# A change to a kernel

A Trainium2 kernel in Tile. Each change is traced through the code before it is run; then its result is given, and at the end why.

## The inputs

From the reference program:

~~~python
D_MODEL = 2048
BATCH = 1
SEQ = 512
DEPTH = 1
MEM_LEN = 256
MIX_W = D_MODEL
LRU_W = MIX_W // 4
LRU_BLOCKS = 4
LRU_CONV = 4
LRU_C = 8.0
ML_W = 3 * MIX_W // 8
ML_HEADS = 4
ML_DH = ML_W // ML_HEADS
ML_QKV_BLOCK = 4
ML_CONV = 4
ML_CHUNK = 128
MO_W = MIX_W - LRU_W - ML_W
MO_HEADS = 6
MO_DH = MO_W // MO_HEADS
MOBA_BLOCK = 256
MOBA_TOPK = 3
MOBA_Q_CHUNK = 16
XA_HEADS = 4
XA_DH = 128
XA_W = XA_HEADS * XA_DH
RMS_EPS = 1e-6
LN_EPS = 1e-5
NEG_INF = -1e30
SPLIT_SIZES = (LRU_W, LRU_W, ML_W, ML_W, ML_W, ML_HEADS, ML_HEADS, MO_W, MO_W, MO_W, MO_W)
IN_COLS = sum(SPLIT_SIZES)
SPLIT_POINTS = tuple(int(v) for v in np.cumsum(SPLIT_SIZES)[:-1])
N_MEM = 256
EPS = 1e-6
NEG = -1e30
POOL_WINDOWS = (2, 4, 8, 16)
POOL_GROUPS = 4
POOL_GW = D_MODEL // 8
POOL_W = POOL_GROUPS * POOL_GW
SWA_CONFIGS = ((128, 1), (512, 4), (2048, 16))
SWA_GROUPS = 3
SWA_HPG = 4
SWA_HEADS = SWA_GROUPS * SWA_HPG
HEAD_DIM = 128
SWA_QKV = SWA_HEADS * HEAD_DIM
BLK = 128
GLA_HEADS = 4
def setup_inputs(seed=0):
    out = dict(first_inputs(seed))
    for name, value in second_inputs(seed + 1).items():
        if name != "x":
            out[name + "_2"] = value
    return out
def setup_inputs(seed=0):
    import zlib
    import numpy as np
    out = dict(_drawn_inputs(seed))
    spreads = {}
    factors = {'lru_ba': 8.0,
     'lru_bx': 8.0,
     'ml_conv_b': 3.846,
     'ml_bi': 8.0,
     'ml_norm_g': 5.972,
     'xa_norm_g': 8.0,
     'mem_norm_g': 8.0,
     'g_mem_2': 8.0,
     'pool_scale_2': 21.849,
     'w_alpha_2': 4.757,
     'b_alpha_2': 8.0,
     'g_gla_2': 8.0,
     'w_br_swa_2': 3.183}
    for name, (base, spread) in spreads.items():
        noise = np.random.default_rng([zlib.crc32(name.encode()), seed]).standard_normal(out[name].shape)
        drawn = base * np.exp(spread * noise) if base else spread * noise
        out[name] = jnp.asarray(drawn.astype(out[name].dtype))
    for name, factor in factors.items():
        out[name] = (out[name] * factor).astype(out[name].dtype)
    return out
~~~

## The kernel

This version passes the check below. Parts that the changes do not touch are left out, as marked.

~~~python
from contextlib import ExitStack
import concourse.bass as bass
import concourse.tile as tile
from concourse import mybir
from concourse.masks import make_identity
from concourse._compat import with_exitstack
F32 = mybir.dt.float32
F32R = mybir.dt.float32r
I32 = mybir.dt.int32
AF = mybir.ActivationFunctionType
ALU = mybir.AluOpType
AX = mybir.AxisListType
P = 128
T = 512
D = 2048
KD = 16
BIG = 1e30
ML_H = 4
ML_DH = 192
MO_H = 6
SWA_HPG = 4
MO_SLOPES = [2.0 ** (-2.0 * (i + 1)) for i in range(4)] + [2.0 ** (-1.0), 2.0 ** (-3.0)]
SWA_SLOPES = [2.0 ** (-8.0 * (i + 1) / 12.0) for i in range(12)]
ISQ128 = 128.0 ** -0.5
PAR = {}
# ... lines 26 to 32 left out
NPAR = _n
@with_exitstack
def kernel_body(ctx: ExitStack, tc: tile.TileContext, I: dict, out: bass.AP, dbg=None):
    nc = tc.nc
    dbg = dbg or {}
    cst = ctx.enter_context(tc.tile_pool(name="cst", bufs=1))
    wp = ctx.enter_context(tc.tile_pool(name="wp", bufs=2))
    hs = ctx.enter_context(tc.tile_pool(name="hs", bufs=1))
    io = ctx.enter_context(tc.tile_pool(name="io", bufs=2))
    dr = ctx.enter_context(tc.tile_pool(name="dr", bufs=1, space=bass.MemoryType.DRAM))
    lin = ctx.enter_context(tc.tile_pool(name="lin", bufs=3, space=bass.MemoryType.PSUM))
    mx = ctx.enter_context(tc.tile_pool(name="mx", bufs=3, space=bass.MemoryType.PSUM))
    tp = ctx.enter_context(tc.tile_pool(name="tp", bufs=2, space=bass.MemoryType.PSUM))
    LD = nc.sync
    ST = nc.sync
    def mxp():
        return mx.tile([P, T], F32, tag="mx", name="mx")
    def tpp():
        return tp.tile([P, T], F32, tag="tp", name="tp")
    ident = cst.tile([P, P], F32, name="ident")
    make_identity(nc, ident)
    ones = cst.tile([P, P], F32, name="ones")
    nc.vector.memset(ones, 1.0)
    par = cst.tile([P, NPAR], F32, name="par")
    LD.dma_start(par, I["cpar"])
    def pc(name, j=0, n=1):
        o = PAR[name][0] + j
        return par[:, o:o + n]
    hpar = cst.tile([P, 96], F32, name="hpar")
    HPO = {}
# ... lines 63 to 68 left out
    gg = cst.tile([P, KD], F32, name="gg")
    nc.vector.tensor_tensor(gg, pc("fin_g", 0, KD), pc("pre_g", 0, KD), op=ALU.mult)
    def hc(name, j):
        return hpar[:, HPO[name] + j:HPO[name] + j + 1]
    dm = cst.tile([P, T], F32, name="dm")
    nc.gpsimd.iota(dm, pattern=[[1, T]], base=-384, channel_multiplier=-1, allow_small_or_imprecise_dtypes=True)
    dw = cst.tile([P, 256], F32, name="dw")
# ... lines 76 to 79 left out
    d32 = cst.tile([P, P], F32, name="d32")
# ... lines 81 to 84 left out
    def reset_mask(pool, tag, parts, chunk, bufs=1):
        t = pool.tile([P, T], F32, tag=tag, name=f"r{chunk}", bufs=bufs)[:parts]
        nc.gpsimd.memset(t, 1.0)
        nc.gpsimd.memset(t.rearrange("p (a b) -> p a b", b=chunk)[:, :, 0:1], 0.0)
        return t
    def split_tiles():
        return (wp.tile([P, 1024], F32R, tag="whi", name="whi", bufs=2),
                wp.tile([P, 1024], F32R, tag="wlo", name="wlo", bufs=2))
    def split_w(src, n):
        hi, lo = split_tiles()
        split_to(hi[:, :n], lo[:, :n], src)
        return hi, lo
    def load_w(src):
        raw = wp.tile([P, 2048], F32, tag="raw", name="raw", bufs=3)
        LD.dma_start(raw[:, :src.shape[1]], src)
        return raw
    def split_to(hi, lo, src):
        nc.scalar.copy(hi, src)
        nc.vector.tensor_tensor(lo, src, hi.bitcast(F32), op=ALU.subtract)
    class Plain:
        def __init__(self, tiles, per=4):
            self.t, self.per = tiles, per
        def hi(self, kt):
            return self.t[kt // self.per][:, 0, kt % self.per]
        def lo(self, kt):
            return self.t[kt // self.per][:, 1, kt % self.per]
    def slot(i, shape, dt=F32, name="sl"):
        return hs.tile(shape, dt, tag=f"s{i}", name=f"{name}{i}")
    def plain(slots):
        return Plain([slot(i, [P, 2, 4, T], F32R, "h") if isinstance(i, int) else i for i in slots])
    def mm3(ps, whi, wlo, H, kt, first, last):
        nc.tensor.matmul(ps, whi, H.hi(kt), start=first, stop=False)
        nc.tensor.matmul(ps, whi, H.lo(kt), start=False, stop=False)
        nc.tensor.matmul(ps, wlo, H.hi(kt), start=False, stop=last)
    def linp():
        return lin.tile([P, T], F32, tag="lin", name="lin")
    def proj_T(units, nk, H, evac):
        ct = 0
        ps = None
        for u in units:
            raw = load_w(u)
            for hf in range(2):
                whi, wlo = split_w(raw[:, hf * 1024:(hf + 1) * 1024], 1024)
                for b in range(8):
                    kt = (hf * 8 + b) % nk
                    if kt == 0:
                        ps = linp()
                    s = slice(b * P, (b + 1) * P)
                    mm3(ps, whi[:, s], wlo[:, s], H, kt, kt == 0, kt == nk - 1)
                    if kt == nk - 1:
                        evac(ct, ps)
                        ct += 1
    def proj_K(units, H, k0, nk, evac):
        for ct in range(units.shape[0]):
# ... lines 139 to 141 left out
            while i < nk:
                n = min(nk - i, (nk + 1) // 2 if nk > 8 else nk)
                whi, wlo = split_w(raw[:, i * P:(i + n) * P], n * P)
                for b in range(n):
                    s = slice(b * P, (b + 1) * P)
                    mm3(ps, whi[:, s], wlo[:, s], H, k0 + i + b, i + b == 0, i + b == nk - 1)
                i += n
            evac(ct, ps)
    SM = ("M2", "M4", "M3", "M5", "M1", "M7", "M6")
    HSRC = {"M2": ("c", "d", ALU.add), "M4": ("d",), "M5": ("a", "b", ALU.add), "M3": ("a",),
            "M1": ("a", "d", ALU.add), "M7": ("b", "d", ALU.subtract), "M6": ("c", "a", ALU.subtract)}
    WSRC = {"M2": ("11",), "M4": ("21", "11", ALU.subtract), "M5": ("22",), "M3": ("12", "22", ALU.subtract),
            "M1": ("11", "22", ALU.add), "M7": ("21", "22", ALU.add), "M6": ("11", "12", ALU.add)}
    MDST = {"M1": (("11", 1.0), ("22", 1.0)), "M2": (("21", 1.0), ("22", -1.0)), "M3": (("12", 1.0), ("22", 1.0)),
            "M4": (("11", 1.0), ("21", 1.0)), "M5": (("11", -1.0), ("12", 1.0)), "M6": (("22", 1.0),), "M7": (("11", 1.0),)}
    class Combos:
        def __init__(self):
            self.t = {m: slot(i, [P, 2, 8, 256], F32R, "c") for i, m in enumerate(SM)}
        def fill(self, xs, m, buf):
            src = HSRC[m]
            for kg in range(2):
                h1, h2 = xs[kg], xs[kg + 2]
                part = {"a": h1[:, :, :256], "c": h1[:, :, 256:], "b": h2[:, :, :256], "d": h2[:, :, 256:]}
                ks = slice(4 * kg, 4 * kg + 4)
                hi, lo = self.t[m][:, 0, ks], self.t[m][:, 1, ks]
                if len(src) == 1:
                    v = part[src[0]]
                else:
                    v = buf(m, kg)
                    eng = nc.gpsimd if m in ("M1", "M7") and kg else nc.vector
                    eng.tensor_tensor(v, part[src[0]], part[src[1]], op=src[2])
                split_to(hi, lo, v)
        def put(self, k, h1, h2, buf):
            part = {"a": h1[:, :256], "c": h1[:, 256:], "b": h2[:, :256], "d": h2[:, 256:]}
            jobs = []
            for m in SM:
                src = HSRC[m]
                hi, lo = self.t[m][:, 0, k], self.t[m][:, 1, k]
                v = part[src[0]]
                if len(src) > 1:
                    v = buf()
                    nc.gpsimd.tensor_tensor(v, part[src[0]], part[src[1]], op=src[2])
                jobs.append((hi, lo, v))
            return jobs
        @staticmethod
        def scale(xs, g, rb):
            for j in range(4):
                for kg in (0, 2, 1, 3):
                    x, gc = xs[kg][:, j], g(4 * kg + j)
                    if j < 2:
                        nc.vector.scalar_tensor_tensor(x, x, gc, rb, op0=ALU.mult, op1=ALU.mult)
                    else:
                        nc.scalar.activation(x, x, AF.Copy, scale=gc)
                        eng = nc.gpsimd if kg else nc.vector
                        eng.tensor_tensor(x, x, rb, op=ALU.mult)
    def proj_S(units, C, fns, lead=None):
        for pr in range(0, len(units), 2):
            r1, r2 = load_w(units[pr]), load_w(units[pr + 1])
            part = {"11": r1[:, :1024], "21": r1[:, 1024:], "12": r2[:, :1024], "22": r2[:, 1024:]}
            ct = [io.tile([P, T], F32, tag="ev", name="ev", bufs=4) for _ in range(2)]
            cc = {f"{t + 1}{j + 1}": fns[pr + j].half(ct[j], t) for j in range(2) for t in range(2)}
            seen = set()
            f1, f2 = fns[pr].src, fns[pr + 1].src
            for m in SM:
                if lead:
                    lead(m)
                src = WSRC[m]
                whi, wlo = split_tiles()
                if len(src) == 1:
                    v = part[src[0]]
                else:
                    v = wp.tile([P, 1024], F32, tag="ws", name="ws")
                    nc.gpsimd.tensor_tensor(v, part[src[0]], part[src[1]], op=src[2])
                split_to(whi, wlo, v)
                ps = linp()[:, :256]
                h = C.t[m]
                for k in range(8):
                    s = slice(k * P, (k + 1) * P)
                    nc.tensor.matmul(ps, whi[:, s], h[:, 0, k], start=(k == 0), stop=False)
                    nc.tensor.matmul(ps, whi[:, s], h[:, 1, k], start=False, stop=False)
                    nc.tensor.matmul(ps, wlo[:, s], h[:, 0, k], start=False, stop=(k == 7))
                p1, p2 = f1(ps), f2(ps)
                for o, sg in MDST[m]:
                    dst, p = cc[o], p1 if o in ("11", "21") else p2
                    if o not in seen:
                        seen.add(o)
                        nc.scalar.activation(dst, p, AF.Copy, scale=sg)
                    else:
                        nc.vector.tensor_tensor(dst, dst, p, op=ALU.add if sg > 0 else ALU.subtract)
            for j in range(2):
                fns[pr + j].finish(ct[j])
    def narrow(raw, n, C, scratch):
        def pack(src, nm):
            t = scratch(nm, [P, 8, 2 * n], F32R)
            split_to(t[:, :, :n], t[:, :, n:], src)
            return t
        w1, w2 = raw[:, 0:8], raw[:, 8:16]
        df = scratch(4, [P, 2, 8, n], F32)
        nc.vector.tensor_tensor(df[:, 0], w1, w2, op=ALU.subtract)
        nc.vector.tensor_tensor(df[:, 1], w2, w1, op=ALU.subtract)
        ps = linp()
        for t, terms in enumerate((((df[:, 0], "M3"), (w2, "M5")), ((w1, "M2"), (df[:, 1], "M4")))):
            i = 0
            for src, m in terms:
                pk = pack(src, 2 * t + i // 16)
                for k in range(8):
                    for q in range(2):
                        nc.tensor.matmul(ps[:2 * n, t * 256:(t + 1) * 256], pk[:, k], C.t[m][:, q, k],
                                         start=(i == 0), stop=(i == 31))
                        i += 1
        return ps[:2 * n]
    def sub(units, a, b):
        return [units[i] for i in range(a, b)]
    scr = {}
    def spill(name, src, view=None):
        d = dr.tile([src.shape[0], T], F32, tag=name, name=name)
        scr[name] = d
        ST.dma_start(d, src)
        if name in dbg:
            nc.gpsimd.dma_start(dbg[name], src)
    def ev_tile():
        return io.tile([P, T], F32, tag="ev", name="ev", bufs=4)
    flip = [0]
    def copy_any(dst, src):
        flip[0] ^= 1
        if flip[0]:
            nc.scalar.copy(dst, src)
        else:
            nc.vector.tensor_copy(dst, src)
    rr = None
    def rescale(t):
        if rr is not None:
            nc.vector.tensor_tensor(t, t, rr, op=ALU.mult)
    def rescale_perm(t, perm):
        if rr is not None:
            tv = t if perm is None else t.rearrange("p (c l) -> p c l", c=perm)
            rv = rr if perm is None else rr.rearrange("p (l c) -> p c l", c=perm)
            nc.vector.tensor_tensor(tv, tv, rv, op=ALU.mult)
    class Raw:
        def __init__(self, name, perm=None):
            self.name, self.perm = name, perm
        def half(self, t, i):
            if self.perm is None:
                return t[:, i * 256:(i + 1) * 256]
            n = 256 // self.perm
            return t.rearrange("p (c l) -> p c l", c=self.perm)[:, :, i * n:(i + 1) * n]
        def src(self, ps):
            return ps if self.perm is None else ps.rearrange("p (l c) -> p c l", c=self.perm)
        def finish(self, t):
            rescale_perm(t, self.perm)
            spill(self.name, t)
    class Silu2(Raw):
        def finish(self, t):
            rescale(t)
            th = io.tile([P, T], F32, tag="th", name="th")
            nc.scalar.activation(th, t, AF.Tanh, scale=0.5)
            nc.vector.scalar_tensor_tensor(t, th, 1.0, t, op0=ALU.add, op1=ALU.mult)
            spill(self.name, t)
    class Tanh(Raw):
        def __init__(self, name, bias):
            super().__init__(name)
            self.bias = bias
        def finish(self, t):
            rescale(t)
            nc.scalar.activation(t, t, AF.Tanh, scale=0.5, bias=self.bias)
            spill(self.name, t)
    def ld_stage(src, n=T):
        t = io.tile([P, T], F32, tag="st", name="st")
        LD.dma_start(t[:, :n], src)
        return t
    def ld_mix(src, parts=P):
        t = mp.tile([P, T], F32, tag="mst", name="mst", bufs=2)[:parts]
        LD.dma_start(t, src)
        return t
    def y_tile():
        return mp.tile([P, T], F32, tag="yo", name="yo", bufs=2)
    class Sq:
        def __init__(self, pool, n=T, tag="acc", bufs=2, eng=None):
            self.n, self.c, self.late = n, 0, None
            self.eng = [eng] if eng else [nc.vector, nc.gpsimd]
            self.a = [pool.tile([P, T], F32, tag=tag, name="acc", bufs=bufs)[:, :n] for _ in self.eng]
        def flush(self):
            if self.late:
                k, q = self.late
                self.eng[k].tensor_tensor(self.a[k], self.a[k], q, op=ALU.add)
                self.late = None
        def add(self, src, scale=1.0, eng=None, late=False):
            self.flush()
            k = self.c % len(self.eng)
            if self.c < len(self.eng):
                nc.scalar.activation(self.a[k], src, AF.Square, scale=scale)
            else:
                q = io.tile([P, T], F32, tag="th", name="sq")[:, :self.n]
                if eng:
                    eng.tensor_tensor(q, src, src, op=ALU.mult)
                else:
                    nc.scalar.activation(q, src, AF.Square, scale=scale)
                self.late = k, q
                if not late:
                    self.flush()
            self.c += 1
        def mean_sq(self, dst_ps, col):
            self.flush()
            m = len(self.a)
            for i in range(self.n // P):
                for k in range(m):
                    nc.tensor.matmul(dst_ps[:, col + i:col + i + 1], self.a[k][:, i * P:(i + 1) * P], ones[:, 0:1],
                                     start=(k == 0), stop=(k == m - 1))
    def rsqrt(r, x, t, n, scale, bias):
        nc.vector.tensor_scalar(t, x, scale, bias, op0=ALU.mult, op1=ALU.add)
        nc.scalar.activation(r, t, AF.Sqrt)
        nc.vector.reciprocal(r, r)
        nc.vector.scalar_tensor_tensor(t, t, -0.5, r, op0=ALU.mult, op1=ALU.mult)
        nc.vector.tensor_tensor(t, t, r, op=ALU.mult)
        nc.vector.scalar_tensor_tensor(r, t, 1.5, r, op0=ALU.add, op1=ALU.mult)
    def rstd_of(ms_ps, col, nt):
        r = io.tile([P, 8], F32, tag="rst", name="rst", bufs=4)
        rsqrt(r[:, 4:4 + nt], ms_ps[:, col:col + nt], r[:, :nt], nt, 1.0 / D, 1e-6)
        return r[:, 4:4 + nt]
    def bcast_cols(cols, nt, pool, tag, bufs=1):
        pb = mxp()
        for i in range(nt):
            dg = io.tile([P, P], F32, tag="dg", name="dg", bufs=2)
            nc.vector.tensor_scalar_mul(dg, ident, cols[:, i:i + 1])
            nc.tensor.matmul(pb[:, i * P:(i + 1) * P], ones, dg, start=True, stop=True)
        rb = pool.tile([P, nt * P], F32, tag=tag, name="rb", bufs=bufs)
        nc.scalar.copy(rb, pb[:, :nt * P])
        return rb
    def load_H(H, names):
        for kt, nm in enumerate(names):
            s = ld_stage(scr[nm])
            split_to(H.hi(kt), H.lo(kt), s)
    class MemKV:
        def __init__(self, src, g, wk_units, wv_units, pre):
            self.src, self.g, self.units, self.pre = src, g, (wk_units, wv_units), pre
            self.d = [dr.tile([P, 1024], F32, tag=f"{pre}{k}", name=f"{pre}{k}") for k in range(2)]
        def unit(self, kind, u, pv, buf):
            if kind == 0 and u == 0:
                self.sq = Sq(io, 256, "ev", 4)
# ... lines 381 to 403 left out
        def finish(self, kind, pv):
            if kind == 0:
                ms = tpp()
                self.sq.mean_sq(ms, 0)
                self.rs = cst.tile([P, 2], F32, tag="mrs", name="mrs")
                nc.vector.tensor_copy(self.rs, rstd_of(ms, 0, 2))
            d = self.d[kind]
            for r in range(2):
                t = io.tile([P, T], F32, tag="th", name="kvt")
                nc.scalar.activation(t, pv[r], AF.Copy, scale=self.rs[:, r:r + 1])
                if kind == 0:
                    pt = tpp()
                    for h in range(4):
                        nc.tensor.transpose(pt[:, h * P:(h + 1) * P], t[:, h * P:(h + 1) * P], ident)
                    nc.scalar.copy(t, pt)
                    ST.dma_start(d.rearrange("p (h b) -> p h b", h=4)[:, :, r * P:(r + 1) * P], t.rearrange("p (h b) -> p h b", h=4))
                else:
                    ST.dma_start(d[:, r * T:(r + 1) * T], t)
        def part(self, kind, buf, ps=linp):
            pv = [ps() for _ in range(2)]
            for u in range(4):
                self.unit(kind, u, pv, buf)
            self.finish(kind, pv)
    def ld_kv(pool, kv):
        kT = pool.tile([P, 4, 256], F32, tag="x4a", name="akT")
        LD.dma_start(kT.rearrange("p a b -> p (a b)"), kv[0])
        vN = [ld_stage(kv[1][:, r * T:(r + 1) * T]) for r in range(2)]
        return kT, vN
    S0 = ExitStack()
    kp_ = S0.enter_context(tc.tile_pool(name="kp0", bufs=1))
    xs = [kp_.tile([P, 4, T], F32, name=f"xc{i}") for i in range(2)]
    xl = slot(6, [P, 8, T], name="xl")
    xs += [xl[:, 0:4], xl[:, 4:8]]
    cs = slot(5, [P, 4, 4, 256], name="cs")
    def cs_buf(m, kg):
        if m in ("M7", "M6"):
            return kp_.tile([P, 4, 256], F32, tag="cs", name="cs")
        return cs[:, (2 if m == "M5" else 0) + kg]
    sq = Sq(io, T, "ev", 4)
    for i in range(8):
        j = 2 * (i % 2)
        LD.dma_start(xs[i // 2][:, j:j + 2], I["xT"][:, 2 * i:2 * i + 2])
        for k in range(2):
            sq.add(xs[i // 2][:, j + k], eng=nc.vector if i % 2 and k else None)
    ms = tpp()
    sq.mean_sq(ms, 0)
    rb = bcast_cols(rstd_of(ms, 0, 4), 4, io, "ev", 4)
    C = Combos()
    C.scale(xs, lambda kt: pc("mix_g", kt), rb)
    mkv = MemKV(I["memT"], "mem_g", I["xa_wk"], I["xa_wv"], "xkv")
    mkv.part(0, lambda i, dt: kp_.tile([P, T], dt, tag="kv", name="kv"))
    wl1 = I["w_in"]
    proj_S(sub(wl1, 0, 2), C, [Raw("mo_q0"), Raw("mo_k0")], lambda m: C.fill(xs, m, cs_buf))
    S0.close()
    PA = ExitStack()
    mp = PA.enter_context(tc.tile_pool(name="mp", bufs=1))
    def log1p_exp_neg_abs(u, a, z):
        nc.vector.scalar_tensor_tensor(a, z, -1.0, z, op0=ALU.mult, op1=ALU.max)
        nc.scalar.activation(a, a, AF.Exp, scale=-1.0)
        nc.vector.tensor_scalar_add(u, a, 1.0)
        nc.vector.scalar_tensor_tensor(a, u, -1.0, a, op0=ALU.add, op1=ALU.subtract)
        nc.scalar.activation(u, u, AF.Ln)
        nc.vector.tensor_tensor(u, u, a, op=ALU.subtract)
    XW = T + 3
    def mtile(tag, shape=None, name=None, bufs=1):
        return mp.tile(shape or [P, XW], F32, tag=tag, name=name or tag, bufs=bufs)
    def mlstm_gates():
        row = lambda tag: mtile(tag)[0:4, :T]
        ig, z, lf, b, e, tmp = (row(t) for t in ("oq", "ok", "ovN", "opT", "osc0", "osc1"))
        M = cst.tile([P, T], F32, tag="rr", name="mM")[0:4]
        gb = mp.tile([4, 2], F32, name="gb")
        LD.dma_start(gb, I["ml_b"])
        for j, (t, o) in enumerate(((ig, 0), (z, 4))):
            lo = ld_mix(scr["ml_if"][8 + o:12 + o], 4)
            LD.dma_start(t, scr["ml_if"][o:o + 4])
            nc.vector.scalar_tensor_tensor(t, t, gb[:, j:j + 1], lo, op0=ALU.add, op1=ALU.add)
# ... lines 480 to 485 left out
        mprev = mp.tile([4, 8], F32, name="mprev")
# ... lines 487 to 498 left out
        nc.scalar.activation(emm, emm, AF.Exp, scale=-1.0)
        ct = tpp()
# ... lines 501 to 506 left out
        col = mp.tile([P, 4, 4, 4], F32, name="mcol")
        colf = col.rearrange("p c q h -> p (c q h)")
        nc.vector.tensor_copy(colf[:, 0:60], ct[:, 0:60])
        wk = mp.tile([P, 3, 4], F32, name="mwk")
        nc.vector.tensor_scalar_mul(wk, col[:, 0:3, 3, :], float(ML_DH) ** -0.5)
        so = tpp()
        sd = mp.tile([4, 3, 4], F32, name="msd")
# ... lines 514 to 516 left out
        sold = mp.tile([P, 3, 4], F32, name="msold")
        nc.vector.tensor_copy(sold.rearrange("p c h -> p (c h)"), so[:, 0:12])
        return dict(col=col, wk=wk, sold=sold, M=M)
    def to_N(src, dst):
        pt = tpp()
        for c in range(4):
            nc.tensor.transpose(pt[:, c * P:(c + 1) * P], src[:, c * P:(c + 1) * P], ident)
        nc.scalar.copy(dst, pt)
        return dst.rearrange("p (a b) -> p a b", a=4)
    def moba_head(h):
# ... lines 527 to 531 left out
        for i in range(4):
# ... lines 533 to 537 left out
            m = mp.tile([P, 4], F32, tag="om", name="om", bufs=2)
# ... lines 539 to 554 left out
    for h in range(MO_H):
# ... lines 556 to 560 left out
        else:
            graw = mtile("ok", [P, KD, 8])
            LD.dma_start(graw, I["w_if"])
            gps = narrow(graw, 8, C, lambda i, sh, dt: mp.tile(sh, dt, tag=("osc0", "osc1", "opT", "ovN", "oq")[i], name="nw"))
# ... lines 565 to 567 left out
            G = mlstm_gates()
    proj_S(sub(wl1, 24, 32), C, [Raw(f"lru_x{j}") for j in range(4)] + [Silu2(f"lru_z{j}") for j in range(4)])
    moba_head(MO_H - 1)
    lc = mp.tile([P, 3, 4], F32, name="lc")
# ... lines 572 to 577 left out
        wa, wx = mtile("bdm", [P, P]), mtile("cmask", [P, P])
# ... lines 579 to 592 left out
        nc.scalar.activation(tr, pr, AF.Tanh, scale=0.5, bias=hc("lru_ba", g))
        nc.scalar.activation(ti, pi, AF.Tanh, scale=0.5, bias=hc("lru_bx", g))
        nc.scalar.activation(a, tr, AF.Exp, scale=lc[:, 0, g:g + 1], bias=lc[:, 0, g:g + 1])
        nc.scalar.activation(tr, tr, AF.Tanh, scale=lc[:, 1, g:g + 1], bias=lc[:, 1, g:g + 1])
# ... lines 597 to 601 left out
        nc.scalar.activation(r, r, AF.Exp, scale=-0.5)
# ... lines 603 to 618 left out
    bdm = mtile("bdm", [P, P])
# ... lines 620 to 625 left out
    bw = mp.tile([P, 3, 6, 4], F32, name="bw")
    LD.dma_start(bw, I["ml_qkv"])
    cmask = mtile("cmask", [P, P])
    nc.gpsimd.memset(cmask, 0.0)
    nc.gpsimd.affine_select(cmask, cmask, pattern=[[1, P]], compare_op=ALU.is_ge, fill=BIG, base=0, channel_multiplier=-1)
    def mlstm_pair(p, G):
        col, wk, sold, M = G["col"], G["wk"], G["sold"], G["M"]
        X = slot(4, [P, 4096], name="mX")
        Y = slot(5, [P, 4096], name="mY")
        Z = slot(6, [P, 4096], name="mZ")
# ... lines 636 to 699 left out
        for hh in range(2):
# ... lines 701 to 703 left out
            sel = mp.tile([4, P], F32, tag="msel", name="msel")
# ... lines 705 to 766 left out
    H = plain([0, 1, 2, 3])
    def take(names, k0):
        for i, nm in enumerate(names):
            t = ld_stage(scr[nm])
            split_to(H.hi(k0 + i), H.lo(k0 + i), t)
    take([f"y_lru{j}" for j in range(4)] + [f"y_mo{j}" for j in range(6)], 0)
    def ev_x1a(ct, ps):
        s = ld_stage(I["xT"][:, ct])
        t = ev_tile()
        nc.vector.tensor_tensor(t, ps, s, op=ALU.add)
        spill(f"x1a_{ct}", t)
    proj_K(I["w_out_a"], H, 0, 10, ev_x1a)
    mkv.part(1, lambda i, dt: mp.tile([P, T], dt, tag=("oq", "ok", "ovN", "opT")[i], name="kv"))
# ... lines 780 to 782 left out
    PB = ExitStack()
    xp = PB.enter_context(tc.tile_pool(name="xp", bufs=1))
    HX = plain([0, 1, 4, 5])
    sq = Sq(xp)
    def ev_x1(ct, ps):
        s = ld_stage(scr[f"x1a_{ct}"])
        t = ev_tile()
        nc.vector.tensor_tensor(t, ps, s, op=ALU.add)
        sq.add(t)
        g = pc("xa_g", ct)
        nc.scalar.activation(HX.hi(ct), t, AF.Copy, scale=g)
        nc.vector.scalar_tensor_tensor(HX.lo(ct), t, g, HX.hi(ct).bitcast(F32), op0=ALU.mult, op1=ALU.subtract)
        spill(f"x1_{ct}", t)
# ... lines 796 to 798 left out
    rx = cst.tile([P, 4], F32, name="rx")
    nc.vector.tensor_copy(rx, rstd_of(ms, 0, 4))
    rb = bcast_cols(rx, 4, xp, "rb")
# ... lines 802 to 809 left out
    HO = plain([xp.tile([P, 2, 4, T], F32R, name="ho")])
    def att_mem_head(q, kT, vN, h, pT, e, done):
        po = mxp()
        for i2 in range(2):
            sp = mxp()
            for a in range(2):
                i = 2 * i2 + a
                nc.tensor.matmul(sp[:, a * 256:(a + 1) * 256], q[:, i * P:(i + 1) * P], kT, start=True, stop=True)
            spv = sp.rearrange("p (a s) -> p a s", a=2)
            m = io.tile([P, 4, 2], F32, tag="am", name="am")
            nc.vector.reduce_max(m[:, 0], spv, axis=AX.X)
            nc.vector.tensor_scalar_mul(m[:, 1], m[:, 0], -ISQ128)
            ee = e[i2].rearrange("p (a s) -> p a s", a=2)
            for a in range(2):
                nc.scalar.activation(ee[:, a], spv[:, a], AF.Exp, scale=ISQ128, bias=m[:, 1, a:a + 1], accum_out=m[:, 2, a:a + 1])
            nc.vector.reciprocal(m[:, 3], m[:, 2])
            for a in range(2):
                nc.vector.tensor_scalar_mul(ee[:, a], ee[:, a], m[:, 3, a:a + 1])
            pt = tpp()
            for s in range(2):
                for a in range(2):
                    nc.tensor.transpose(pt[:, (2 * s + a) * P:(2 * s + a + 1) * P], ee[:, a, s * P:(s + 1) * P], ident)
            for s in range(2):
                copy_any(pT[s][:, i2 * 256:(i2 + 1) * 256], pt[:, s * 256:(s + 1) * 256])
        for s in range(2):
            nc.tensor.matmul(po, vN[s][:, h * P:(h + 1) * P], pT[s], start=(s == 0), stop=(s == 1))
        done(h, po)
# ... lines 837 to 846 left out
    s1 = Sq(xp, T, "acc", 2, nc.vector)
    s2 = Sq(xp, T, "acc", 2, nc.gpsimd)
    C = Combos()
    pair, jobs = [None], []
    sums, nsum = wp.tile([P, 2048], F32, tag="raw", name="hsum", bufs=3), [0]
    def sum_buf():
        nsum[0] = (nsum[0] + 1) % 8
        return sums[:, nsum[0] * 256:(nsum[0] + 1) * 256]
    def ev_x2(i, ps):
        ct = i // 2 + 8 * (i % 2)
# ... lines 857 to 860 left out
        nc.vector.tensor_tensor(t, ps, s, op=ALU.add)
        s1.add(t, late=True)
        s2.add(t, scale=pc("fin_g", ct), late=True)
        spill(f"x2_{ct}", t)
        if i % 2 == 0:
            pair[0] = wp.tile([P, 1024], F32, tag="ws", name="hn")
# ... lines 867 to 880 left out
    m2 = io.tile([P, 8], F32, tag="rst", name="rst2", bufs=4)
# ... lines 882 to 884 left out
    r12 = io.tile([P, 8], F32, tag="rst", name="r12", bufs=4)
# ... lines 886 to 892 left out
    PE_ = ExitStack()
    mp = PE_.enter_context(tc.tile_pool(name="mp2", bufs=1))
    wl2 = I["w_in_2"]
    u0 = 0
    def seg_proj(fns):
        nonlocal u0
        proj_S(sub(wl2, u0, u0 + len(fns)), C, fns)
        u0 += len(fns)
    def m2t(name="m2"):
        return mp.tile([P, T], F32, tag="m2", name=name, bufs=4)
    rcw = mp.tile([P, 16], F32, name="rcw")
    nc.gpsimd.iota(rcw, pattern=[[1, 16]], base=1, channel_multiplier=0, allow_small_or_imprecise_dtypes=True)
    nc.vector.reciprocal(rcw, rcw)
    def pool_group(g):
        w = 2 << g
        wpl = mp.tile([P, 2, 256], F32, tag="x4b", name="pw")
        LD.dma_start(wpl, I["w_pool"][:, g])
        pl = mp.tile([P, 2, T], F32, tag="x4a", name="pp")
        for j in range(2):
            x = m2t("px")
            LD.dma_start(x, scr[f"pa{2 * g + j}"])
            cur = x
            for lv in range(g + 1):
                sh = 1 << lv
                nx = m2t("ps")
                nc.vector.tensor_copy(nx[:, 0:sh], cur[:, 0:sh])
                nc.vector.tensor_tensor(nx[:, sh:], cur[:, sh:], cur[:, :T - sh], op=ALU.add)
                cur = nx
            nc.vector.scalar_tensor_tensor(pl[:, j], cur, 1.0 / w, x, op0=ALU.mult, op1=ALU.subtract)
            nc.vector.tensor_tensor(cur[:, 0:w], cur[:, 0:w], rcw[:, 0:w], op=ALU.mult)
            nc.vector.tensor_tensor(pl[:, j, 0:w], cur[:, 0:w], x[:, 0:w], op=ALU.subtract)
        for d in range(2):
            ps = mxp()
            for j in range(2):
                nc.tensor.matmul(ps, wpl[:, j, d * P:(d + 1) * P], pl[:, j], start=(j == 0), stop=(j == 1))
            z = ld_mix(scr[f"pg{2 * g + d}"])
            y = y_tile()
            nc.vector.scalar_tensor_tensor(y, ps, hc("pool_s", 2 * g + d), z, op0=ALU.mult, op1=ALU.mult)
            spill(f"y_a{2 * g + d}", y)
    lraw = mp.tile([P, KD, 16], F32, tag="x4a", name="lraw")
    LD.dma_start(lraw, I["w_lr"])
    lps = narrow(lraw, 16, C, lambda i, sh, dt: mp.tile(sh, dt, tag="m2", name="nw", bufs=4))
# ... lines 935 to 937 left out
    for g in range(4):
        f = [Raw(f"pa{2 * g}"), Raw(f"pa{2 * g + 1}"), Silu2(f"pg{2 * g}"), Silu2(f"pg{2 * g + 1}")]
        seg_proj(f)
    seg_proj([Raw(f"mq{j}") for j in range(4)] + [Silu2(f"mz{j}") for j in range(4)])
    nkT, nvN = ld_kv(mp, nkv)
    def mem_done(h, po):
        z = ld_mix(scr[f"mz{h}"])
        y = y_tile()
        nc.vector.scalar_tensor_tensor(y, po, 0.5, z, op0=ALU.mult, op1=ALU.mult)
        spill(f"y_m{h}", y)
# ... lines 948 to 952 left out
    PERM = {0: None, 1: 4, 2: 16}
    for hh in range(4):
        seg_proj([Raw(f"s{n}{g}{hh}", PERM[g]) for g in range(3) for n in ("q", "k", "v")] + [Silu2(f"sz{hh}")])
        pool_group(hh)
    for h in range(4):
        seg_proj([Raw(f"cq{h}"), Raw(f"ck{h}"), Raw(f"cv{2 * h}"), Raw(f"cv{2 * h + 1}"),
                  Silu2(f"cg{2 * h}"), Silu2(f"cg{2 * h + 1}")])
    for i in range(4):
        seg_proj([Tanh(f"g{i}_{d}", hc("b_merge", 16 * i + d)) for d in range(16)])
    def unperm(g, ap):
        return ap if g == 0 else ap.rearrange("p (l c) -> p c l", c=PERM[g])
    def asperm(g, ap):
        return ap if g == 0 else ap.rearrange("p (c l) -> p c l", c=PERM[g])
    ss = mp.tile([P, 3, 3, 4, 4], F32, name="ss")
    swt = [slot(i, [P, 4096], name="sw") for i in range(2)]
    def p_slice(hh, g, b):
        t = swt[hh // 2][:, 2048 * (hh % 2):]
        if g == 0:
            o = 0 if b == 0 else 128 + 256 * (b - 1)
            return t[:, o:o + (128 if b == 0 else 256)]
        o = 896 + 512 * (g - 1) + 128 * b
        return t[:, o:o + 128]
    def swa_scores(hh):
        for g in range(3):
# ... lines 977 to 999 left out
            nm = io.tile([P, 8], F32, tag="rst", name="wnm", bufs=4)[:, 0:4]
# ... lines 1001 to 1004 left out
    for hh in range(4):
        swa_scores(hh)
    def swa_merge():
# ... lines 1008 to 1010 left out
        la = mp.tile([4, 2, T], F32, tag="x4a", name="wla")
# ... lines 1012 to 1036 left out
    def swa_out(hh):
        acc = m2t("wacc")
        for g in range(3):
            vN = to_N(ld_mix(scr[f"sv{g}{hh}"]), m2t("wvN"))
            po = mxp()
            for b in range(4):
# ... lines 1043 to 1048 left out
                pT = mp.tile([P, 256], F32, tag="x4b" if b % 2 else "x4a", name="wpT")
# ... lines 1050 to 1062 left out
    for hh in range(4):
# ... lines 1064 to 1074 left out
    wl_ = mp.tile([32, 2, T], F32, tag="x4a", name="wal")
# ... lines 1076 to 1078 left out
    def gla_head(h):
        A = slot(0, [P, 8, T], name="gA")
        B = slot(1, [P, 8, T], name="gB")
# ... lines 1082 to 1097 left out
        nc.scalar.activation(z, bc, AF.Exp, scale=1.0 / 16)
# ... lines 1099 to 1101 left out
        nc.scalar.activation(kt_, bc, AF.Exp, scale=-1.0 / 16)
# ... lines 1103 to 1125 left out
        S = {0: None}
# ... lines 1127 to 1167 left out
    for i, (nm, nk, w, gi, sl) in enumerate((("y_a", 8, "w_br_pool", 0, (4, 5)), ("y_m", 4, "w_br_mem", 3, (6,)),
                                             ("y_b", 4, "w_br_swa", 1, (4,)), ("y_c", 8, "w_br_gla", 2, (5, 6)))):
        yh = plain(sl)
        load_H(yh, [f"{nm}{j}" for j in range(nk)])
        def ev_branch(ct, ps, i=i, gi=gi):
            g = ld_stage(scr[f"g{gi}_{ct}"])
            if i == 0:
                nc.vector.scalar_tensor_tensor(mg(ct), g, 1.0, ps, op0=ALU.add, op1=ALU.mult)
            else:
                t = ev_tile()
                nc.vector.scalar_tensor_tensor(t, g, 1.0, ps, op0=ALU.add, op1=ALU.mult)
                nc.gpsimd.tensor_tensor(mg(ct), mg(ct), t, op=ALU.add)
        proj_T(sub(I[w], 0, nk), nk, yh, ev_branch)
    FP = ExitStack()
    fp = FP.enter_context(tc.tile_pool(name="fp", bufs=1))
    H = plain([4, 0, 5, 6])
    for kt in range(KD):
        nc.scalar.activation(H.hi(kt), mg(kt), AF.Copy, scale=0.5)
        nc.vector.scalar_tensor_tensor(H.lo(kt), mg(kt), 0.5, H.hi(kt).bitcast(F32), op0=ALU.mult, op1=ALU.subtract)
    xmt = [slot(i, [P, 8, T], name="xm") for i in (2, 3)]
    rb1 = ld_stage(scr["rb1"])
    oft = [slot(1, [P, 8, T], name="of"), fp.tile([P, 8, T], F32, name="of2")]
    of = lambda kt: oft[kt // 8][:, kt % 8]
    sq = Sq(fp, T, "acc", 1, nc.vector)
    def ev_o(ct, ps):
        sq.add(ps)
        nc.vector.tensor_scalar_mul(of(ct), ps, pc("post_g", ct))
        t = xmt[ct // 8][:, ct % 8]
        LD.dma_start(t, scr[f"x2_{ct}"])
        nc.vector.scalar_tensor_tensor(t, t, pc("fin_g", ct), rb1, op0=ALU.mult, op1=ALU.mult)
# ... lines 1198 to 1200 left out
    rb = bcast_cols(rstd_of(ms, 0, 4), 4, fp, "rb")
    for kt in range(KD):
        eng = nc.gpsimd if kt % 3 == 2 else nc.vector
        o = of(kt)
        eng.tensor_tensor(o, o, rb, op=ALU.mult)
# ... lines 1206 to 1208 left out
def _layout(inputs):
# ... lines 1210 to 1212 left out
    def blocks(m):
        k, c = m.shape
        nk = k // 128
        cpu = 16 // nk
        u = c // (128 * cpu)
        return np.ascontiguousarray(m.reshape(nk, 128, u, cpu, 128).transpose(2, 1, 3, 0, 4)).reshape(u, 128, 2048)
    def rows_n(m):
        return np.ascontiguousarray(m.reshape(4, 4, 128, 512).transpose(0, 2, 1, 3)).reshape(4, 128, 2048)
    def actT(x):
        n = x.shape[0]
        return np.ascontiguousarray(x.T.reshape(16, 128, n).transpose(1, 0, 2))
    def mlp(off=0):
        s = []
        for p in range(2):
            for h in (2 * p, 2 * p + 1):
                s.append(slice(off + h * 192, off + h * 192 + 128))
            for h in (2 * p, 2 * p + 1):
                s.append(slice(off + h * 192 + 128, off + h * 192 + 192))
        return s
    def ml_order(v):
        return np.concatenate([v[..., s] for s in mlp()], axis=-1)
    o = {}
    o["xT"], o["memT"], o["mem2T"] = actT(a["x"][0]), actT(a["mem"][0]), actT(a["mem_2"][0])
    W = w["w_in"]
    cols = []
    for h in range(6):
        for b in (3336, 4104, 4872, 5640):
            cols.append(W[:, b + h * 128:b + (h + 1) * 128])
    cols.append(W[:, 0:1024])
    cols += [W[:, s] for s in mlp(1024)] + [W[:, s] for s in mlp(1792)] + [W[:, s] for s in mlp(2560)]
    o["w_in"] = blocks(np.concatenate(cols, axis=1))
    o["w_if"] = np.ascontiguousarray(W[:, 3328:3336].reshape(16, 128, 8).transpose(1, 0, 2))
    Wo = w["w_out"]
    tiles = lambda m: np.ascontiguousarray(
        m.reshape(-1, 128, 16, 128).transpose(2, 1, 0, 3)).reshape(16, 128, -1)
    o["w_out_a"] = tiles(np.concatenate([Wo[0:512], Wo[1280:2048]], axis=0))
# ... lines 1249 to 1252 left out
    W = w["w_in_2"]
    off = np.cumsum([0, 1024, 1024, 1536, 1536, 1536, 512, 512, 512, 1024, 1024, 16, 512, 512, 8192]).tolist()
    t = lambda b, j: W[:, off[b] + j * 128:off[b] + (j + 1) * 128]
    cols = []
    for g in range(4):
        cols += [t(0, 2 * g), t(0, 2 * g + 1), t(1, 2 * g), t(1, 2 * g + 1)]
    cols += [t(11, j) for j in range(4)] + [t(12, j) for j in range(4)]
    for hh in range(4):
        for g in range(3):
            cols += [t(2, 4 * g + hh), t(3, 4 * g + hh), t(4, 4 * g + hh)]
        cols.append(t(5, hh))
    for h in range(4):
        cols += [t(6, h), t(7, h), t(8, 2 * h), t(8, 2 * h + 1), t(9, 2 * h), t(9, 2 * h + 1)]
    cols.append(W[:, off[13]:])
    o["w_in_2"] = blocks(np.concatenate(cols, axis=1))
    o["w_lr"] = np.ascontiguousarray(W[:, off[10]:off[11]].reshape(16, 128, 16).transpose(1, 0, 2))
    o["mem_wk"], o["mem_wv"] = rows_n(w["w_mem_kv_2"][:, :512]), rows_n(w["w_mem_kv_2"][:, 512:])
    for n in ("pool", "swa", "gla", "mem"):
        o["w_br_" + n] = blocks(w[f"w_br_{n}_2"])
    o["w_out_2"] = blocks(w["w_out_2"])
    col = lambda v: v.reshape(-1, 128).T
    taps = lambda m: m.reshape(4, -1, 128).transpose(2, 1, 0).reshape(128, -1)
    pars = dict(mix_g=col(w["mix_norm_g"]), lru_cw=taps(w["lru_conv_w"]), lru_cb=col(w["lru_conv_b"]),
                lru_ba=col(w["lru_ba"]), lru_bx=col(w["lru_bx"]), lru_lam=col(w["lru_lambda"]),
                ml_cw=taps(ml_order(w["ml_conv_w"])), ml_cb=col(ml_order(w["ml_conv_b"])),
# ... lines 1278 to 1293 left out
def kernel(**inputs):
    import numpy as np
    import concourse.bacc as bacc
    from concourse.bass_utils import run_bass_kernel_spmd
    arrays = {f"in_{k}": v for k, v in _layout(inputs).items()}
    nc = bacc.Bacc("TRN2", target_bir_lowering=False, num_devices=1)
    I = {k[3:]: nc.dram_tensor(k, v.shape, mybir.dt.from_np(v.dtype), kind="ExternalInput").ap() for k, v in arrays.items()}
    out = nc.dram_tensor("out_0_dram", (D, T), F32, kind="ExternalOutput").ap()
    with tile.TileContext(nc) as tc:
        kernel_body(tc, I, out)
    r = run_bass_kernel_spmd(nc, [arrays], core_ids=[0])
    return np.ascontiguousarray(np.asarray(r.results[0]["out_0_dram"]).T)[None]
~~~

## The check

Each version is built for the chip and then run in the instruction-level simulator with its race detector on. The run must end, and the outputs must be finite and agree with the reference within bounds. A version can fail by a data race, a semaphore race, a deadlock, NaN or inf, wrong values, a read of memory that it has not written, or a refusal by the build. The simulator fills memory that was never written with NaN and refuses most reads of bytes that still belong to an earlier tile. Tile gives a tile its slot at its first write; tiles of one tag take their slots in the order in which the code first writes them, while other ready work may be reordered; a deadlock over slots is found when the kernel is built.

## Change 1, to the kernel above

~~~diff
--- before.py
+++ after.py
@@ -147,72 +147,60 @@
                     mm3(ps, whi[:, s], wlo[:, s], H, k0 + i + b, i + b == 0, i + b == nk - 1)
                 i += n
             evac(ct, ps)
-    SM = ("M2", "M4", "M3", "M5", "M1", "M7", "M6")
-    HSRC = {"M2": ("c", "d", ALU.add), "M4": ("d",), "M5": ("a", "b", ALU.add), "M3": ("a",),
-            "M1": ("a", "d", ALU.add), "M7": ("b", "d", ALU.subtract), "M6": ("c", "a", ALU.subtract)}
-    WSRC = {"M2": ("11",), "M4": ("21", "11", ALU.subtract), "M5": ("22",), "M3": ("12", "22", ALU.subtract),
-            "M1": ("11", "22", ALU.add), "M7": ("21", "22", ALU.add), "M6": ("11", "12", ALU.add)}
-    MDST = {"M1": (("11", 1.0), ("22", 1.0)), "M2": (("21", 1.0), ("22", -1.0)), "M3": (("12", 1.0), ("22", 1.0)),
-            "M4": (("11", 1.0), ("21", 1.0)), "M5": (("11", -1.0), ("12", 1.0)), "M6": (("22", 1.0),), "M7": (("11", 1.0),)}
+    SM = ("a", "b", "s2", "s3", "s1", "s4", "d")
+    HSRC = {"s1": ("c", "d", ALU.add), "s2": ("s1", "a", ALU.subtract), "s3": ("a", "c", ALU.subtract),
+            "s4": ("b", "s2", ALU.subtract)}
+    WSRC = {"a": "11", "b": "21", "s2": "t2", "s3": "t3", "s1": "t1", "s4": "22", "d": "t4"}
+    WSUM = {"t1": ("12", "11"), "t2": ("22", "t1"), "t3": ("22", "12"), "t4": ("21", "t2")}
+    MDST = {"a": (("11", None), ("12", None)), "b": (("11", "11"),), "s2": (("12", "12"),), "s3": (("21", "12"),),
+            "s1": (("22", "21"), ("12", "12")), "s4": (("12", "12"),), "d": (("21", "21"),)}
     class Combos:
         def __init__(self):
             self.t = {m: slot(i, [P, 2, 8, 256], F32R, "c") for i, m in enumerate(SM)}
-        def fill(self, xs, m, buf):
-            src = HSRC[m]
+        def fill(self, part, m):
+            for v in ("s1", "s2") if m == "s2" else (m,):
+                if v in HSRC and (v, m) != ("s1", "s1"):
+                    x, y, op = HSRC[v]
+                    for kg in range(2):
+                        eng = nc.gpsimd if kg else nc.vector
+                        eng.tensor_tensor(part[v][kg], part[x][kg], part[y][kg], op=op)
             for kg in range(2):
-                h1, h2 = xs[kg], xs[kg + 2]
-                part = {"a": h1[:, :, :256], "c": h1[:, :, 256:], "b": h2[:, :, :256], "d": h2[:, :, 256:]}
                 ks = slice(4 * kg, 4 * kg + 4)
-                hi, lo = self.t[m][:, 0, ks], self.t[m][:, 1, ks]
-                if len(src) == 1:
-                    v = part[src[0]]
-                else:
-                    v = buf(m, kg)
-                    eng = nc.gpsimd if m in ("M1", "M7") and kg else nc.vector
-                    eng.tensor_tensor(v, part[src[0]], part[src[1]], op=src[2])
-                split_to(hi, lo, v)
+                split_to(self.t[m][:, 0, ks], self.t[m][:, 1, ks], part[m][kg])
         def put(self, k, h1, h2, buf):
             part = {"a": h1[:, :256], "c": h1[:, 256:], "b": h2[:, :256], "d": h2[:, 256:]}
-            jobs = []
-            for m in SM:
-                src = HSRC[m]
-                hi, lo = self.t[m][:, 0, k], self.t[m][:, 1, k]
-                v = part[src[0]]
-                if len(src) > 1:
-                    v = buf()
-                    nc.gpsimd.tensor_tensor(v, part[src[0]], part[src[1]], op=src[2])
-                jobs.append((hi, lo, v))
-            return jobs
+            for m, (x, y, op) in HSRC.items():
+                part[m] = buf()
+                nc.gpsimd.tensor_tensor(part[m], part[x], part[y], op=op)
+            return [(self.t[m][:, 0, k], self.t[m][:, 1, k], part[m]) for m in SM]
         @staticmethod
-        def scale(xs, g, rb):
-            for j in range(4):
-                for kg in (0, 2, 1, 3):
+        def scale(xs, g, rb, kgs):
+            for kg in kgs:
+                for j in range(4):
                     x, gc = xs[kg][:, j], g(4 * kg + j)
-                    if j < 2:
+                    if j % 2:
                         nc.vector.scalar_tensor_tensor(x, x, gc, rb, op0=ALU.mult, op1=ALU.mult)
                     else:
                         nc.scalar.activation(x, x, AF.Copy, scale=gc)
-                        eng = nc.gpsimd if kg else nc.vector
+                        eng = nc.gpsimd if j else nc.vector
                         eng.tensor_tensor(x, x, rb, op=ALU.mult)
     def proj_S(units, C, fns, lead=None):
         for pr in range(0, len(units), 2):
             r1, r2 = load_w(units[pr]), load_w(units[pr + 1])
             part = {"11": r1[:, :1024], "21": r1[:, 1024:], "12": r2[:, :1024], "22": r2[:, 1024:]}
-            ct = [io.tile([P, T], F32, tag="ev", name="ev", bufs=4) for _ in range(2)]
+            ct = [ev_tile() for _ in range(2)]
             cc = {f"{t + 1}{j + 1}": fns[pr + j].half(ct[j], t) for j in range(2) for t in range(2)}
-            seen = set()
             f1, f2 = fns[pr].src, fns[pr + 1].src
             for m in SM:
                 if lead:
                     lead(m)
-                src = WSRC[m]
-                whi, wlo = split_tiles()
-                if len(src) == 1:
-                    v = part[src[0]]
-                else:
-                    v = wp.tile([P, 1024], F32, tag="ws", name="ws")
-                    nc.gpsimd.tensor_tensor(v, part[src[0]], part[src[1]], op=src[2])
-                split_to(whi, wlo, v)
+                v = WSRC[m]
+                for nm in ("t1", "t2") if m == "s2" else (v,):
+                    if nm in WSUM and nm not in part:
+                        x, y = WSUM[nm]
+                        part[nm] = part[y] if nm == "t4" else wp.tile([P, 1024], F32, tag="ws", name="ws")
+                        nc.gpsimd.tensor_tensor(part[nm], part[x], part[y], op=ALU.subtract)
+                whi, wlo = split_w(part[v], 1024)
                 ps = linp()[:, :256]
                 h = C.t[m]
                 for k in range(8):
@@ -220,30 +208,27 @@
                     nc.tensor.matmul(ps, whi[:, s], h[:, 0, k], start=(k == 0), stop=False)
                     nc.tensor.matmul(ps, whi[:, s], h[:, 1, k], start=False, stop=False)
                     nc.tensor.matmul(ps, wlo[:, s], h[:, 0, k], start=False, stop=(k == 7))
-                p1, p2 = f1(ps), f2(ps)
-                for o, sg in MDST[m]:
-                    dst, p = cc[o], p1 if o in ("11", "21") else p2
-                    if o not in seen:
-                        seen.add(o)
-                        nc.scalar.activation(dst, p, AF.Copy, scale=sg)
+                for o, x in MDST[m]:
+                    p = f1(ps) if o in ("11", "21") else f2(ps)
+                    if x is None:
+                        nc.scalar.copy(cc[o], p)
                     else:
-                        nc.vector.tensor_tensor(dst, dst, p, op=ALU.add if sg > 0 else ALU.subtract)
+                        nc.vector.tensor_tensor(cc[o], cc[x], p, op=ALU.add)
             for j in range(2):
                 fns[pr + j].finish(ct[j])
     def narrow(raw, n, C, scratch):
-        def pack(src, nm):
-            t = scratch(nm, [P, 8, 2 * n], F32R)
+        def pack(src, i):
+            t = scratch(i, [P, 8, 2 * n], F32R)
             split_to(t[:, :, :n], t[:, :, n:], src)
             return t
         w1, w2 = raw[:, 0:8], raw[:, 8:16]
-        df = scratch(4, [P, 2, 8, n], F32)
-        nc.vector.tensor_tensor(df[:, 0], w1, w2, op=ALU.subtract)
-        nc.vector.tensor_tensor(df[:, 1], w2, w1, op=ALU.subtract)
+        df = scratch(3, [P, 8, n], F32)
+        nc.vector.tensor_tensor(df, w2, w1, op=ALU.subtract)
+        p1, p2, p3 = pack(w1, 0), pack(w2, 1), pack(df, 2)
         ps = linp()
-        for t, terms in enumerate((((df[:, 0], "M3"), (w2, "M5")), ((w1, "M2"), (df[:, 1], "M4")))):
+        for t, terms in enumerate((((p1, "a"), (p2, "b")), ((p1, "s1"), (p3, "d")))):
             i = 0
-            for src, m in terms:
-                pk = pack(src, 2 * t + i // 16)
+            for pk, m in terms:
                 for k in range(8):
                     for q in range(2):
                         nc.tensor.matmul(ps[:2 * n, t * 256:(t + 1) * 256], pk[:, k], C.t[m][:, q, k],
@@ -435,10 +420,9 @@
     xl = slot(6, [P, 8, T], name="xl")
     xs += [xl[:, 0:4], xl[:, 4:8]]
     cs = slot(5, [P, 4, 4, 256], name="cs")
-    def cs_buf(m, kg):
-        if m in ("M7", "M6"):
-            return kp_.tile([P, 4, 256], F32, tag="cs", name="cs")
-        return cs[:, (2 if m == "M5" else 0) + kg]
+    halves = lambda c, t: [xs[c + i][:, :, t * 256:(t + 1) * 256] for i in range(2)]
+    part = {"a": halves(0, 0), "c": halves(0, 1), "b": halves(2, 0), "d": halves(2, 1), "s1": [cs[:, 0], cs[:, 1]],
+            "s2": [cs[:, 2], cs[:, 3]], "s3": halves(0, 0), "s4": halves(0, 0)}
     sq = Sq(io, T, "ev", 4)
     for i in range(8):
         j = 2 * (i % 2)
@@ -449,11 +433,19 @@
     sq.mean_sq(ms, 0)
     rb = bcast_cols(rstd_of(ms, 0, 4), 4, io, "ev", 4)
     C = Combos()
-    C.scale(xs, lambda kt: pc("mix_g", kt), rb)
+    def lead(m):
+        if m in ("a", "b"):
+            C.scale(xs, lambda kt: pc("mix_g", kt), rb, (0, 1) if m == "a" else (2, 3))
+        if m == "d":
+            for i in range(2):
+                dc = xs[i][:, :, 256:]
+                (nc.gpsimd.tensor_copy if i else nc.scalar.copy)(dc, part["d"][i])
+            part["d"] = halves(0, 1)
+        C.fill(part, m)
     mkv = MemKV(I["memT"], "mem_g", I["xa_wk"], I["xa_wv"], "xkv")
     mkv.part(0, lambda i, dt: kp_.tile([P, T], dt, tag="kv", name="kv"))
     wl1 = I["w_in"]
-    proj_S(sub(wl1, 0, 2), C, [Raw("mo_q0"), Raw("mo_k0")], lambda m: C.fill(xs, m, cs_buf))
+    proj_S(sub(wl1, 0, 2), C, [Raw("mo_q0"), Raw("mo_k0")], lead)
     S0.close()
     PA = ExitStack()
     mp = PA.enter_context(tc.tile_pool(name="mp", bufs=1))
@@ -951,8 +943,15 @@
         e = [m2t("ae") for _ in range(2)]
         att_mem_head(q, nkT[:, h], nvN, h, pT, e, mem_done)
     PERM = {0: None, 1: 4, 2: 16}
+    swa_fns = []
+    for hp in range(2):
+        hh2 = (2 * hp, 2 * hp + 1)
+        swa_fns += [Raw(f"s{n}0{hh}") for hh in hh2 for n in ("q", "k")] + [Raw(f"sv0{hh}") for hh in hh2]
+        swa_fns += [Silu2(f"sz{hh}") for hh in hh2]
+        for g in range(1, 3):
+            swa_fns += [Raw(f"s{n}{g}{hh}", PERM[g]) for hh in hh2 for n in ("q", "k")] + [Raw(f"sv{g}{hh}", PERM[g]) for hh in hh2]
     for hh in range(4):
-        seg_proj([Raw(f"s{n}{g}{hh}", PERM[g]) for g in range(3) for n in ("q", "k", "v")] + [Silu2(f"sz{hh}")])
+        seg_proj(swa_fns[10 * hh:10 * hh + 10])
         pool_group(hh)
     for h in range(4):
         seg_proj([Raw(f"cq{h}"), Raw(f"ck{h}"), Raw(f"cv{2 * h}"), Raw(f"cv{2 * h + 1}"),
@@ -1257,10 +1256,12 @@
     for g in range(4):
         cols += [t(0, 2 * g), t(0, 2 * g + 1), t(1, 2 * g), t(1, 2 * g + 1)]
     cols += [t(11, j) for j in range(4)] + [t(12, j) for j in range(4)]
-    for hh in range(4):
+    for hp in range(2):
+        hh2 = (2 * hp, 2 * hp + 1)
         for g in range(3):
-            cols += [t(2, 4 * g + hh), t(3, 4 * g + hh), t(4, 4 * g + hh)]
-        cols.append(t(5, hh))
+            cols += [t(b, 4 * g + hh) for hh in hh2 for b in (2, 3)] + [t(4, 4 * g + hh) for hh in hh2]
+            if g == 0:
+                cols += [t(5, hh) for hh in hh2]
     for h in range(4):
         cols += [t(6, h), t(7, h), t(8, 2 * h), t(8, 2 * h + 1), t(9, 2 * h), t(9, 2 * h + 1)]
     cols.append(W[:, off[13]:])
~~~

### Trace

1. The diff, in its order:
- `SM`, `HSRC`, `WSRC`, `WSUM`, `MDST`: the seven products become the Winograd form; `WSUM` holds weight sums t1 to t4.
- `Combos.fill`: reads a `part` dictionary of paired [P,4,256] views and builds s1 to s4 on VectorE and GpSimd.
- `Combos.put`: four sums from `sum_buf` instead of five.
- `Combos.scale`: takes `kgs`, with a new split of the engines.
- `proj_S`: `ct` comes from `ev_tile` (tag "ev"); weight sums are kept in `part` on tag "ws" of pool `wp`; the evacuation adds `cc[x]` to `p` into `cc[o]`.
- `narrow`: one difference, three packs, products a, b, s1, d.
- First phase: `halves`, `part` and `lead`; scaling moves inside the first `proj_S`.
- `swa_fns` and the columns of `w_in_2`: reordered in pairs.

2. Algebra. The input blocks are [[a,b],[c,d]] and the weight blocks [[11,12],[21,22]]. The code has s1=c+d, s2=s1−a, s3=a−c, s4=b−s2, t1=12−11, t2=22−t1, t3=22−12, t4=21−t2. Output 11 is a·11 + b·21. Output 12 starts as a·11 and gains s2·t2; "21" is then set to 12 plus s3·t3; "22" is set to 21 plus s1·t1; 12 gains s1·t1 and s4·22; 21 gains d·t4. These are Winograd's identities, with the sign of t4 absorbed. Each `cc[x]` is read before it moves on: s1 lists "22" before "12", and "22" reads "21" before d changes it. The values are right.

3. Do the views agree when "21" takes `cc["12"]`? That mixes the layout of `fns[pr]` with that of `fns[pr+1]`, so both need one PERM. In `swa_fns` the pairs for each hp are (q0,k0), (q0,k0), (v0,v0), (sz,sz), then three pairs for g=1 and three for g=2, 20 entries in all. The slices of ten begin on pair boundaries. The layout loop emits q and k for both heads, v for both, then t(5) for both when g is 0, in the same order. This closes.

4. `narrow`. The first time half is w1·a + w2·b. The second is w1·(c+d) + (w2−w1)·d = w1·c + w2·d. `i` runs 0 to 31 for each `t`, so `start` and `stop` fall right; the first group is finished when the second `start` clears the bank's bits, and the Trainium skill's PSUM page says that clearing leaves the data. Scratch takes four live tiles, `df` and three packs: four different tags in the first call, and the four "m2" slots in the second. It fits.

5. `fill` in the first phase. `cs` is slot 5 and `xl` slot 6; `C.t["s4"]` and `C.t["d"]` take those slots at their first write. At s2, s1 is written to cs[:,0:2] and s2 to cs[:,2:4]. At s3, a is overwritten by a−c, after s2 read it. At s1 only the split of cs[:,0:2] runs. At s4, b−s2 goes over the a halves for both kg before the first split writes slot 5, so `cs` has had its last read. At d, the copies to the c halves read `xl` before the split writes slot 6, and c was last read at s3. This order has no hazard.

6. `rb` on tag "ev". It now lives until `lead("b")`, while `ct[0]` and `ct[1]` are first written at m="a". Live tiles are `rb`, two `ct`, and the accumulators of `mkv`, which end at `mean_sq` in `finish`, before `proj_S`. Three of four slots are needed, and slots come from a free pool. The unprinted part of `unit` could hold others; the printed lines show none.

7. `put`. Four sums per call in a ring of eight let two calls stand side by side, and `HSRC` order writes s1 before s2 and s2 before s4. The draining of `jobs` is in unprinted lines of `ev_x2`, so nothing is drawn from the later place of d in the job list.

8. The "ws" tag in `proj_S`. The allocation is `wp.tile([P, 1024], F32, tag="ws", name="ws")` with no `bufs`, and the pool is `tc.tile_pool(name="wp", bufs=2)`. Two slots serve the tag. By hand for the first pair:
- m="a" uses "11" and m="b" uses "21": no ws tile.
- m="s2": the loop over ("t1","t2") makes t1 (slot 0) and t2 (slot 1). `split_w(part["t2"], 1024)` reads t2.
- m="s3": `v` is "t3", in `WSUM` and absent from `part`, so a third ws tile is made and first written by GpSimd, 22−12.
- m="s1": `split_w(part["t1"], 1024)` reads t1.
- m="s4": uses "22".
- m="d": t4 is written in place over t2 and split.

9. Is t1 or t2 free when t3 is first written? t1 still has the reads at s1 to come, and t2 the read at d and then its use as t4. A tile is released only after all of its accessors, so both slots are held and t3 must wait.

10. Could the scheduler run the s1 split of t1 ahead of t3 and so free slot 0? That split writes new `whi` and `wlo` tiles. Their tags have two slots and are first written in code order. The `whi` of m="s3" comes before that of m="s1", and its first write is `nc.scalar.copy(hi, src)` with `src` = t3. So t3 waits for the reads of t1, those reads wait for the `whi` of s1 to be first written, that waits for the `whi` of s3, and that one waits for t3. Freeing t2 instead needs the `whi` of d, later still. The cycle does not depend on timing.

11. Does anything stop the build earlier? The new operands are SBUF tensors on VectorE, GpSimd and ScalarE; PSUM is read only by `nc.scalar.copy` and `nc.vector.tensor_tensor`, one PSUM input each. The removed code had at most one ws tile pending at a time, each read at once by its own split; keeping t1 and t2 across s3 is new. `ev_tile` is a closure defined before the first call. Tracing reaches the end, and scheduling comes after it.

12. Weighing. The algebra, layout order, in-place reuse and `narrow` hold. The certain fault is three simultaneously live "ws" tiles in two slots, in the first `proj_S` call and on every schedule. The forecast is that the build finds a slot deadlock.

Verdict before the run: it deadlocks (chance of passing: 4 in 100).

### Result

The version deadlocked.

~~~text
DeadlockException: Deadlock detected!
Tile ws_633 (needed by I-634, InstTensorTensor from kernel.py::202) is waiting for a slot of tag 'ws' (without tag= or offset=, a tile's tag is its name) of pool 'wp' (bufs=2); all of that tag's slots are held by ws_593, ws_595.
Tile mX4_7233 (needed by I-7237, InstMemset from kernel.py::645) is waiting for a slot of tag 's4' of pool 'hs' (bufs=1); all of that tag's slots are held by c4_209.
Tile mZ6_7235 (needed by I-7236, InstMemset from kernel.py::644) is waiting for a slot of tag 's6' of pool 'hs' (bufs=1); all of that tag's slots are held by c6_211.
Tile msel_7437 (needed by I-7438, InstTensorCopy from kernel.py::697) is waiting for a slot of tag 'msel' (without tag= or offset=, a tile's tag is its name) of pool 'mp' (bufs=1); all of that tag's slots are held by msel_7357.
Tile raw_1175 (needed by I-1176, InstDMACopy from kernel.py::99) is waiting for a slot of tag 'raw' (without tag= or offset=, a tile's tag is its name) of pool 'wp' (bufs=3); all of that tag's slots are held by raw_488, raw_781, raw_783.
Tile bdm_5014 (needed by I-5016, InstDMACopy from kernel.py::571) is waiting for a slot of tag 'bdm' (without tag= or offset=, a tile's tag is its name) of pool 'mp' (bufs=1); all of that tag's slots are held by bdm_4971.
Tile cmask_5015 (needed by I-5017, InstDMACopy from kernel.py::572) is waiting for a slot of tag 'cmask' (without tag= or offset=, a tile's tag is its name) of pool 'mp' (bufs=1); all of that tag's slots are held by cmask_4972.
If the tiles on a line above must be live at the same time, raise bufs= for their tag or give some of them another tag.
  line 1303, in kernel: with tile.TileContext(nc) as tc:
~~~

## Trying a fix

Steps 8 to 10 found this fault: ws_633 is t3, waiting in pool wp behind ws_593 and ws_595, which are t1 and t2. The repair must remove the third live "ws" tile; after t1, block "12" has only t3 as reader, so its bytes can hold t3.

~~~diff
--- before.py
+++ after.py
@@ -199,5 +199,5 @@
                     if nm in WSUM and nm not in part:
                         x, y = WSUM[nm]
-                        part[nm] = part[y] if nm == "t4" else wp.tile([P, 1024], F32, tag="ws", name="ws")
+                        part[nm] = part[y] if nm in ("t3", "t4") else wp.tile([P, 1024], F32, tag="ws", name="ws")
                         nc.gpsimd.tensor_tensor(part[nm], part[x], part[y], op=ALU.subtract)
                 whi, wlo = split_w(part[v], 1024)
~~~

Only t1 and t2 now take "ws" slots, so two suffice. The write of t3 over "12" follows t1's read, and no product uses "12" directly; "22" lies in the other half of that raw tile and stays intact. No space is added. What remains is a fault the deadlock hid, perhaps in the long life of `rb` or in left-out lines; the trace's other steps make that unlikely. Chance of passing: 88 in 100.

The patched version passed the check.

The pass confirms that two "ws" slots carry the whole check once t3 has other bytes; the patched version was not run on a chip. The patch cures the fault. It gives up block "12" as loaded: t3 now waits for t1's read of it. By the count of step 8 a third "ws" slot would also do, if space allows, but no run tried it. The forecast says "Only t1 and t2 now take "ws" slots"; that holds in `proj_S`, but `ev_x2` also takes one under `name="hn"`.

## Why change 1 failed

The deciding rule is the check's own: a tile gets its slot at its first write, and tiles of one tag are first written in code order. The reads that would free a "ws" slot therefore cannot overtake the product that waits for one. The earlier kernel's `proj_S` asked for a ws tile only in the five of its seven products whose `WSRC` entry has two terms, and each tile was read only by that product's own split.

On a chip. The build stops while the instructions are being ordered, so no program exists and nothing reaches a chip.

The trace in hindsight. Steps 8 to 10 decided it, and they hold: the build's message and the pass of the patched version bear them out.

Steps 6 and 7 left the unprinted parts of `unit` and `ev_x2` open. The patched version keeps the product order, the in-place reuse of step 5, the pairing of `swa_fns` and the packs of `narrow`, so its pass supports them together, though no run tested any of them alone.

To carry over. When temporaries that were consumed at once become values shared across later products, count for each product in order how many tiles of that tag still have a read to come, and compare with `bufs`. Then check whether the access that would free one waits, through data or through the first-write order of some tag, for the tile that lacks a slot.
